# A change to a kernel

A Trainium2 kernel in raw Bass. Each change is traced through the code before it is run; then its result is given, and at the end why.

## The inputs

From the reference program:

~~~python
D_MODEL = 1024
BATCH = 1
SEQ = 256
DEPTH = 2
N_EVEN = (DEPTH + 1) // 2
N_ODD = DEPTH // 2
EPS = 1e-6
CONF_WIDTH = D_MODEL // 2
CONF_KERNEL = 31
LRU_WIDTH = D_MODEL // 2
LRU_HEADS = 8
LRU_HEAD_DIM = LRU_WIDTH // LRU_HEADS
LRU_CONV = 4
LRU_C = 8.0
AB_IN = 2 * CONF_WIDTH + 2 * LRU_WIDTH
AB_OUT = CONF_WIDTH + LRU_WIDTH
ML_HEADS = 8
ML_V_DIM = D_MODEL
ML_HEAD_V = ML_V_DIM // ML_HEADS
ML_HEAD_QK = ML_HEAD_V // 2
ML_QK_DIM = ML_HEADS * ML_HEAD_QK
ML_CHUNK = 64
ML_IN = 2 * ML_QK_DIM + 2 * ML_V_DIM + 2 * ML_HEADS
D_FF = int(math.ceil(8 * D_MODEL / 3 / 256)) * 256
GRID_W = 64
CTX_LEN = 256
N_Q_HEADS = 8
N_KV_HEADS = 2
GQA_GROUP = N_Q_HEADS // N_KV_HEADS
HEAD_DIM = 64
WINDOW = 128
ATT_BLOCK = 128
ROPE_BASE = 10000.0
Q_DIM = N_Q_HEADS * HEAD_DIM
KV_DIM = N_KV_HEADS * HEAD_DIM
SG_GROUPS = 8
SG_HEAD = 64
SG_WIDTH = SG_GROUPS * SG_HEAD
SG_CHUNK = 128
EVEN_IN = Q_DIM + 2 * KV_DIM + 2 * SG_WIDTH
EVEN_MIX = Q_DIM + SG_WIDTH
CONV_WIDTH = D_MODEL
def setup_inputs(seed=0):
    out = dict(first_inputs(seed))
    for name, value in second_inputs(seed + 1).items():
        if name != "x":
            out[name + "_2"] = value
    return out
def setup_inputs(seed=0):
    import zlib
    import numpy as np
    out = dict(_drawn_inputs(seed))
    spreads = {}
    factors = {'lru_b_a': 8.0,
     'lru_b_x': 8.0,
     'ctx_2': 6.314,
     'c_ctx_2': 2.826,
     'b_ada_2': 2.928,
     'g_norm2_2': 3.016,
     'attn_sink_2': 8.0,
     'g_sgu_2': 6.092,
     'b_spatial_2': 6.629,
     'b_router_group_2': 8.0,
     'b_router_expert_2': 8.0}
    for name, (base, spread) in spreads.items():
        noise = np.random.default_rng([zlib.crc32(name.encode()), seed]).standard_normal(out[name].shape)
        drawn = base * np.exp(spread * noise) if base else spread * noise
        out[name] = __import__('jax').numpy.asarray(drawn.astype(out[name].dtype))
    for name, factor in factors.items():
        out[name] = (out[name] * factor).astype(out[name].dtype)
    return out
~~~

## The kernel

This version passes the check below. Parts that the changes do not touch are left out, as marked.

~~~python
from contextlib import ExitStack
import concourse.bass as bass
from concourse import mybir
F32 = mybir.dt.float32
ALU = mybir.AluOpType
ACT = mybir.ActivationFunctionType
AX = mybir.AxisListType.X
P = 128
D = 1024
KT = D // P
T = 256
TT = T // P
DFF = 2816
FT = DFF // P
CH = 512
RING = 6
SLOT = KT * CH
# ... lines 18 to 23 left out
HEADS = 8
# ... lines 25 to 59 left out
class Turns:
    def __init__(self, engine):
        self.engine, self.given, self.taken = engine, {}, {}
    def give(self, instruction, sem):
        instruction.then_inc(sem, 1)
        self.given[sem] = self.given.get(sem, 0) + 1
    def take(self, sem, n=1):
        self.taken[sem] = self.taken.get(sem, 0) + n
        self.engine.wait_ge(sem, self.taken[sem])
    def own(self, sem, but=0):
        if self.given[sem] > but:
            self.engine.wait_ge(sem, self.given[sem] - but)
def build(nc, a, out):
    with ExitStack() as ctx:
# ... lines 74 to 77 left out
        ring = sb("ring", [P, RING, SLOT])
# ... lines 79 to 81 left out
        work = sb("work", [P, WORK])
# ... lines 83 to 85 left out
        ones = sb("ones", [P, P])
# ... lines 87 to 94 left out
        silu_c = sb("silu_c", [P, KT, 2])
        ada = sb("ada", [P, 2, 48, 2])
        scale_g = sb("scale_g", [P, 5, KT])
        rstd = sb("rstd", [P, T])
# ... lines 99 to 103 left out
        tmp = sb("tmp", [P, 2, T])
        crowd = ctx.enter_context(nc.sbuf_tensor("crowd", [P, 1], mybir.dt.int32))
        ps = ctx.enter_context(nc.psum_tensor("ps", [P, 8, 512], F32))
# ... lines 107 to 112 left out
        def region(at, *shape, n=P):
            size = 1
            for s in shape:
                size *= s
            assert at + size <= WORK
            w = work[0:n, at:at + size]
            if len(shape) == 2:
                return w.rearrange("p (a b) -> p a b", a=shape[0])
            return w
# ... lines 122 to 128 left out
        ones_row = ones[32:33, :]
# ... lines 130 to 135 left out
        den_a = region(6276, HTL, T)
        bx = region(7300, HTL, T)
# ... lines 138 to 143 stand in the diff
        k_m = region(1024, HTL, T)
        v_m = region(2048, TT, D)
# ... lines 146 to 148 left out
        dexp = region(8960, 2, 384)
        pm = region(9728, 2, 384)
# ... lines 151 to 166 left out
        pt = region(9728, 2, 2 * T)
# ... lines 168 to 198 left out
        slot_loaded = [sem(f"slot{s}_loaded") for s in range(RING)]
        tiles_act = sem("tiles_for_act")
        tiles_dve = sem("tiles_for_dve")
        memsets = sem("memsets_done")
        vchain = sem("vector_step_done")
        achain = sem("scalar_step_done")
# ... lines 205 to 211 stand in the diff
                 "k_ctx k_rope_read q_rope_read rotated scores_read maxima exps probs pt_ready att_out logits_read "
                 "router_max router_exp router_done router_gap router_gexp cgate cvalue bgate "
                 "htok_ready chosen_ready crowd_ready").split()
        S = {n: sem(n) for n in names}
# ... lines 216 to 218 left out
        chunks = []
        def chunk(src, nk=KT, cols=CH):
# ... lines 221 to 235 stand in the diff
                    chunk(a["w_ff_down"][l, c, :, k0:k0 + nk, :], nk=nk)
# ... lines 237 to 244 stand in the diff
        chunk(a["w_even_kv"], cols=256)
        for c in range(3):
            chunk(a["w_even"][c])
        for c in range(2):
            chunk(a["w_even_out"][c])
        moe_first = [len(chunks)]
        for n in range(3 * NEXP):
            chunk(None)
        for c in (2, 4, 3, 5, 0, 1):
            chunk(a["w_odd"][c])
        for c in range(2):
            chunk(a["w_odd_out"][c])
        moe_first.append(len(chunks))
# ... lines 258 to 263 stand in the diff
        block = ctx.enter_context(nc.Block())
        @block.tensor
        def _(pe):
# ... lines 267 to 272 stand in the diff
                if owner[b] is not None:
                    pe.wait_ge(*owner[b])
            def close_bank(b, last, full, free, reads=1):
                turn.give(last, full)
                bank_of[full].append(b)
                freed[free] = freed.get(free, 0) + reads
                owner[b] = (free, freed[free])
            def next_bank():
                state["bank"] = (state["bank"] + 1) % 4
                open_bank(state["bank"])
                return state["bank"]
            def stat_bank():
                state["stat"] ^= 1
                open_bank(4 + state["stat"])
                return 4 + state["stat"]
            def next_chunk():
                n = state["chunk"]
                state["chunk"] += 1
                pe.wait_ge(slot_loaded[n % RING], 16 * (n // RING + 1))
                _, nk, cols = chunks[n]
                return n, ring[:, n % RING, 0:nk * cols].rearrange("p (k c) -> p k c", k=nk)
            def release(n, full):
                released[n] = (full, turn.given[full])
            def product(w, m, rhs, full, free, ready=None, nready=KT):
# ... lines 297 to 303 left out
                close_bank(b, last, full, free)
                return b
            def dense(rhs, full, free, ready=None, nready=KT):
                n, w = next_chunk()
                for m in range(w.shape[2] // P):
                    product(w, m, rhs, full, free, ready, nready)
                    ready = None
                release(n, full)
            def stats(n=KT):
                b = stat_bank()
                for k in range(n):
# ... lines 315 to 329 stand in the diff
            close_bank(b, mm(ps[:, b, 0:HALF], ones_row, rowv("g_sgu"), start=True, stop=True),
                       tiles_act, S["rows_spread"])
            b = stat_bank()
            close_bank(b, mm(ps[:, b, 0:8], ones_row, rowv("sink"), start=True, stop=True),
                       tiles_act, S["rows_spread"])
            stats()
            dense(h, tiles_act, S["glu_gate"], S["h_ready"])
# ... lines 337 to 345 stand in the diff
                for g in range(2):
# ... lines 347 to 354 stand in the diff
                last = mm(ps[:, b, 0:T], ones[:], cv[:, j, :], start=(j == 0), stop=(j == HTL - 1))
            close_bank(b, last, tiles_dve, S["ln_mean"])
            stats(HTL)
            def project_norm(src, nready):
                dense(src, tiles_act, S["proj_copied"], S["mixed"], nready)
# ... lines 360 to 366 stand in the diff
                    ng, wg = next_chunk()
                    nu, wu = next_chunk()
                    for m in range(wg.shape[2] // P):
                        gate_bank.append(product(wg, m, h, tiles_act, S["ffn_gate_read"], ready))
                        ready = None
# ... lines 372 to 378 stand in the diff
                        n, w = next_chunk()
                        nk = w.shape[1]
                        for m in range(4):
                            for k in range(k0, k0 + nk):
                                if c == 0 and m == 0:
                                    turn.take(S["hidden"])
                                last = mm(ps[:, m, 0:T], w[:, k - k0, m * P:(m + 1) * P], ff[:, k, :],
                                          start=(k == 0), stop=(k == FT - 1))
                            if k0 + nk == FT:
                                close_bank(m, last, tiles_act, S["proj_copied"])
                        if k0 + nk < FT:
                            turn.give(last, down_part)
# ... lines 391 to 397 stand in the diff
            b = stat_bank()
            for t in range(TT):
# ... lines 400 to 403 left out
            close_bank(b, last, tiles_dve, S["gates_tok"])
            for c in range(2):
                dense(h, tiles_act, S["mo"])
            turn.take(S["gates_tok"])
            b = stat_bank()
# ... lines 409 to 412 left out
            close_bank(b, last, tiles_dve, S["gates_head"])
            for c in range(2):
                n, w = next_chunk()
                for t in range(TT):
                    b = next_bank()
                    for k in range(KT):
                        mm(ps[:, b, :], h[:, k, t * P:(t + 1) * P], w[:, k, :], start=(k == 0), stop=False)
# ... lines 420 to 427 stand in the diff
                last = nc.tensor.transpose(ps[:, b, 8 * t:8 * t + 8], ghead[:, 0, t * P:(t + 1) * P],
                                           ident[0:8, 0:8])
            close_bank(b, last, tiles_dve, S["acol_ready"])
            def head_scores(n):
                b = next_bank()
                close_bank(b, mm(ps[:, b, 0:T], sel8[:, n, :], ghead[:, 2, :], start=True, stop=True),
                           tiles_dve, S["exponents"])
                b = next_bank()
                lo = 64 * (n % 2)
                kk, qq = k_m[lo:lo + 64, n // 2, :], q_m[lo:lo + 64, n // 2, :]
                mm(ps[:, b, 0:T], kk[:, 0:P], qq, start=True, stop=True)
                close_bank(b, mm(ps[:, b, T:T + P], kk[:, P:T], qq[:, P:T], start=True, stop=True),
                           tiles_dve, S["weighted"])
            turn.take(S["gate_expm"])
            turn.take(S["mq"], 4)
# ... lines 443 to 453 stand in the diff
                close_bank(7, mm(ps[:, 7, P:T], ones[:], pm[:, n % 2, T:T + P], start=False, stop=True,
                                 skip_group_check=True), tiles_act, S["den_read"])
                open_bank(6)
                mm(ps[:, 6, 0:T], v_m[:, 0, n * P:(n + 1) * P], pm[:, n % 2, 0:T], start=True, stop=False,
                   skip_group_check=True)
                close_bank(6, mm(ps[:, 6, P:T], v_m[:, 1, n * P:(n + 1) * P], pm[:, n % 2, T:T + P],
                                 start=False, stop=True, skip_group_check=True), tiles_dve, S["head_out"])
            for n in range(HEADS):
                turn.take(S["squares"])
                b = stat_bank()
# ... lines 464 to 470 stand in the diff
            product(w, 0, hc, tiles_act, S["kraw_ready"], S["hc_ready"])
            product(w, 0, h, tiles_act, S["kraw_ready"], S["h_ready"])
            b = next_bank()
            for t in range(4):
                src = hc if t < 2 else h
                for k in range(KT):
                    last = mm(ps[:, b, t * P:(t + 1) * P], src[:, k, (t % 2) * P:(t % 2 + 1) * P],
                              w[:, k, P:2 * P], start=(k == 0), stop=(k == KT - 1))
            close_bank(b, last, tiles_act, S["vals"])
            release(n, tiles_act)
            dense(h, tiles_act, S["qraw_ready"])
# ... lines 482 to 499 left out
            for j in range(HTL):
                b = next_bank()
                close_bank(b, mm(ps[:, b, 0:T], perm[:, 0, :], q_a[:, j, :], start=True, stop=True),
                           tiles_dve, S["q_rope_read"])
            def att_scores(i):
                n, t = i // 2, i % 2
                lo = 64 * (n % 2)
                b = next_bank()
                close_bank(b, mm(ps[:, b, :], q_a[lo:lo + 64, n // 2, t * P:(t + 1) * P], kd[lo:lo + 64, n // 4, :],
                                 start=True, stop=True), tiles_dve, S["scores_read"])
# ... lines 510 to 525 stand in the diff
                    open_bank(b)
                lo = 64 * (n % 2)
                for k in range(4):
                    last = mm(ps[lo:lo + 64, b, t * P:(t + 1) * P], v_a[:, k, 64 * (n // 4):64 * (n // 4) + 64],
                              pt[:, i % 2, k * P:(k + 1) * P], start=(k == 0), stop=(k == 3))
                if i % 4 == 3:
                    close_bank(b, last, tiles_act, S["att_out"])
# ... lines 533 to 602 left out
            def all_tokens(e_, first):
                with pe.Fori(0, NEXP // 2) as i:
                    for e in range(2):
# ... lines 606 to 609 left out
                        mm(ps[:, 3, P:T], ones[:], dg[:, e, P:T], start=True, stop=True).then_inc(e_["row_full"], 1)
                        pe.wait_ge(slot_loaded[slots[0]], 16 * i + loads[0])
                        pe.wait_ge(slot_loaded[slots[1]], 16 * i + loads[1])
# ... lines 613 to 623 left out
                        pe.wait_ge(slot_loaded[slots[2]], 16 * i + loads[2])
# ... lines 625 to 641 left out
            def gathered_tokens(e_, first):
                gather(e_, 0)
                with pe.Fori(0, NEXP // 2) as i:
                    pe.wait_ge(e_["xg_ready"], 2 * i + 2)
                    for e in range(2):
                        slots, loads, (wg, wu, _) = matrices(first, e)
                        for j, w in enumerate((wg, wu)):
                            pe.wait_ge(slot_loaded[slots[j]], 16 * i + loads[j])
# ... lines 650 to 658 left out
                    for e in range(2):
                        slots, loads, (_, _, wd) = matrices(first, e)
                        pe.wait_ge(slot_loaded[slots[2]], 16 * i + loads[2])
# ... lines 662 to 682 left out
            ready = S["h_ready"]
            for free, full in (("cgate", tiles_act), ("cvalue", tiles_dve)) * 2 + (("bgate", tiles_act),) * 2:
                dense(h, full, S[free], ready)
                ready = None
# ... lines 687 to 691 left out
        def _(sp):
            for dst, src in ((vec[:], a["vec"]), (con[:], a["con"]), (misc[32:33, :], a["row"]), (misc[0:8, 0:SELS], a["sel"]), (gw[:], a["gate_w"]),
                             (rw[:], a["router_w"]), (wsp[:], a["w_sp"]), (bsp[:], a["b_sp"])):
                sp.dma_start(dst, src).then_inc(consts_loaded, 16)
            def load(n):
                if n >= RING:
                    sp.wait_ge(*released[n - RING])
                put(n)
            def put(n):
                src, nk, cols = chunks[n]
                sp.dma_start(ring[:, n % RING, 0:nk * cols].rearrange("p (k c) -> p k c", k=nk), src).then_inc(
                    slot_loaded[n % RING], 16)
            def load_experts(l):
# ... lines 705 to 707 left out
                for j, (w, e) in enumerate(order):
                    n = first + j
                    sp.wait_ge(*released[n - RING])
                    sp.dma_start(ring[:, n % RING, :], weights[w][l, e]).then_inc(slot_loaded[n % RING], 16)
                sp.wait_ge(S["crowd_ready"], l + 1)
                most = sp.value_load(crowd[0:1, 0:1])
                def rest(done):
                    with sp.Fori(0, NEXP // 2 - 1) as i:
                        for j, (w, e) in enumerate(order):
                            s_, per, at = done(w, e)
                            sp.wait_ge(s_, per * i + at)
                            slot = (first + j) % RING
                            sp.dma_start(ring[:, slot, :], weights[w][l, 2 * i + (2 + e)]).then_inc(
# ... lines 721 to 739 left out
        def _(pool):
            for dst, value in ((ones[:], 1.0), (bd[:], 0.0), (cpad[:, :, 0:CK - 1], 0.0), (rpad[:, :, 0:LK - 1], 0.0),
                               (eps[:], EPS), (zeros[:], 0.0)):
                nc.gpsimd.memset(dst, value).then_inc(memsets, 1)
        @block.scalar
        def _(act):
            turn = Turns(act)
            where = iter(bank_of[tiles_act])
            def A(out_, in_, f, bias=0.0, scale=1.0, **kw):
                return nc.scalar.activation(out_, in_, f, bias=bias, scale=scale, **kw)
            def tile():
                turn.take(tiles_act)
                return ps[:, next(where), :]
            def squares(src, ready=None, n=KT):
                for k in range(n):
                    if ready is not None:
                        turn.take(ready)
                    turn.give(A(sq[:, k, :], src[:, k, :], ACT.Square), S["squares"])
# ... lines 758 to 765 stand in the diff
                for half in range(2):
                    act.dma_start(bd[64 * half:64 * half + 64, g, :, 64 * half:64 * half + 64],
                                  a["lru_w"][g, half]).then_inc(blocks_loaded, 16)
            act.wait_ge(consts_loaded, 16 * 8)
            turn.give(A(silu_c[:], v("c").rearrange("p (a b) -> p a b", b=2), ACT.Sigmoid), S["c_sigmoid"])
            turn.give(A(sgu_g[:], tile()[:, 0:HALF], ACT.Copy), S["rows_spread"])
            turn.give(A(sink[:], tile()[:, 0:8], ACT.Copy), S["rows_spread"])
# ... lines 773 to 776 left out
            for j in range(HTL):
                turn.give(A(sgate[:, j, :], tile()[:, 0:T], ACT.Sigmoid, bias=b_in[:, 4 + j:5 + j]), S["glu_gate"])
            for j in range(HTL):
                turn.give(A(rpad[:, j, LK - 1:], tile()[:, 0:T], ACT.Identity, bias=b_in[:, 12 + j:13 + j]),
                          S["rec_in"])
# ... lines 782 to 789 stand in the diff
            turn.take(S["lam_abs"])
            turn.give(A(lamt[:, 4:8], lamt[:, 0:4], ACT.Exp, scale=-1.0), achain)
            turn.own(achain)
            turn.give(A(lamt[:, 8:12], lamt[:, 4:8], ACT.Ln, bias=1.0), S["lam_ln"])
            turn.take(S["lam_rate"])
            turn.own(S["lru_gate"])
            for j in range(HTL):
                last = A(th[:, j, :], th[:, j, :], ACT.Tanh, scale=lamt[:, 16 + j:17 + j])
# ... lines 798 to 824 stand in the diff
            for j in range(HTL):
                turn.give(A(q_m[:, j, :], tile()[:, 0:T], ACT.Identity, bias=mb[:, j:j + 1]), S["mq"])
            turn.take(S["kb_scaled"])
            for j in range(HTL):
                turn.give(A(k_m[:, j, :], tile()[:, 0:T], ACT.Identity, bias=lamt[:, 20 + j:21 + j], scale=0.125),
                          S["mk"])
            for j in range(KT):
                turn.give(A(so[:, j, :], tile()[:, 0:T], ACT.Sigmoid, bias=mb[:, 8 + j:9 + j]), S["mo"])
            turn.take(S["f_abs"])
            turn.give(A(ghead[:, 2, :], ghead[:, 2, :], ACT.Exp, scale=-1.0), achain)
            turn.own(achain)
            turn.give(A(ghead[:, 2, :], ghead[:, 2, :], ACT.Ln, bias=1.0), S["f_ln"])
# ... lines 837 to 860 stand in the diff
            squares(ctxr)
            norm_root(D, root_c)
            squares(x, S["x_ready"])
            norm_root(D)
            for s in range(2):
                turn.give(A(kraw[:, s, :], tile()[:, 0:T], ACT.Copy), S["kraw_ready"])
            turn.give(A(v_a[:], tile().rearrange("p (a b) -> p a b", a=4), ACT.Copy), S["vals"])
            for j in range(HTL):
                turn.give(A(q_a[:, j, :], tile()[:, 0:T], ACT.Copy), S["qraw_ready"])
# ... lines 870 to 873 left out
            for kv in range(2):
                turn.give(A(kd[:, kv, 0:T], tile()[:, 0:T], ACT.Copy), S["k_ctx"])
# ... lines 876 to 878 left out
            turn.own(S["z_sq"])
            turn.give(A(small[:, 6:8], small[:, 4:6], ACT.Sqrt, bias=eps[:], scale=1.0 / HALF), S["z_root"])
            def att_exp(i):
                turn.take(S["maxima"])
                turn.give(A(pexp[:, i % 2, :], sm[:, i % 2, :], ACT.Exp, bias=small[:, 10 + i % 2:11 + i % 2],
                            accum_out=small[:, 12 + i % 2:13 + i % 2]), achain)
# ... lines 885 to 895 stand in the diff
                squares(x, S["x_added"])
                norm_root(D)
            latent_norm()
            def experts(l):
                e_ = E[l]
                for t in range(TT):
                    turn.take(S["router_max"])
                    turn.give(A(rt[:, 5, 0:4], lg[:, t, 0:4], ACT.Exp, bias=small[:, 20:21],
# ... lines 904 to 911 left out
                with act.If(most > CAP):
                    with act.Fori(0, NEXP // 2) as i:
                        for e in range(2):
                            act.wait_ge(e_["row_full"], 2 * i + e + 1)
                            A(gb[:, e, :], ps[:, 3, 0:T], ACT.Copy).then_inc(e_["row_copied"], 1)
# ... lines 917 to 919 left out
                with act.Else():
                    def slots_in(pair):
                        for b in range(2):
                            act.wait_ge(e_["gathered"], 2 * pair + b + 1)
                            A(xg[:, 4 * b:4 * b + 4, :], ps[:, 2 + b, :].rearrange("p (a b) -> p a b", a=4),
                              ACT.Copy).then_inc(e_["xg_ready"], 1)
                    slots_in(0)
                    with act.Fori(0, NEXP // 2) as i:
# ... lines 928 to 931 left out
                        for b in range(2):
                            act.wait_ge(e_["turned"], 2 * i + b + 1)
                            A(yt[:, b * 512:(b + 1) * 512], ps[:, 2 + b, :], ACT.Copy).then_inc(e_["yt_ready"], 1)
# ... lines 935 to 946 left out
        def _(dve):
# ... lines 948 to 951 left out
            def step(instruction, signal=vchain):
                turn.give(instruction, signal)
                turn.own(signal)
            def tile():
                turn.take(tiles_dve)
                return ps[:, next(where), :]
            def stt(out_, in0, scalar, in1, op0, op1):
                return V.scalar_tensor_tensor(out=out_, in0=in0, scalar=scalar, in1=in1, op0=op0, op1=op1)
            def inverse_root(src=root):
                turn.take(S["roots"])
                step(V.reciprocal(rstd[:], src[:]))
# ... lines 963 to 974 stand in the diff
            dve.wait_ge(consts_loaded, 16 * 8)
            step(stt(lamt[:, 0:4], v("lam"), -1.0, v("lam"), ALU.mult, ALU.max), S["lam_abs"])
            step(V.tensor_scalar(lamt[:, 20:24], v("ml_b")[:, 4:8], 0.125, None, ALU.mult), S["kb_scaled"])
            turn.take(S["c_sigmoid"])
            step(V.tensor_tensor(silu_c[:], silu_c[:], v("c").rearrange("p (a b) -> p a b", b=2), ALU.mult),
                 S["silu_c"])
# ... lines 981 to 1005 left out
            step(V.tensor_scalar(lamt[:, 16:20], lamt[:, 12:16], LRU_C / 2, None, ALU.mult), S["lam_rate"])
# ... lines 1007 to 1017 left out
            for j in range(HTL):
                turn.give(V.tensor_tensor_scan(den_a[:, j, :], th[:, j, :], bx[:, j, :], 0.0, ALU.mult, ALU.add),
                          vchain)
            turn.own(vchain)
            turn.take(S["gelu_in"], HTL)
            step(V.tensor_tensor(ymix[:, HTL:KT, :], den_a[:], gin[:], ALU.mult))
            step(V.tensor_scalar(tmp[:, 0, :], tile()[:, 0:T], 1.0 / HALF, None, ALU.mult), S["ln_mean"])
            for j in range(HTL):
                step(V.tensor_tensor(cv[:, j, :], cv[:, j, :], tmp[:, 0, :], ALU.subtract), S["ln_centred"])
            inverse_root()
            for j in range(HTL):
                step(stt(cv[:, j, :], cv[:, j, :], v("ln_g")[:, j:j + 1], rstd[:], ALU.mult, ALU.mult))
                step(V.tensor_scalar(cv[:, j, :], cv[:, j, :], v("ln_b")[:, j:j + 1], None, ALU.add), S["ln_normed"])
# ... lines 1031 to 1036 stand in the diff
                for m in range(FT):
                    turn.take(S["ffn_sig"])
# ... lines 1039 to 1044 stand in the diff
            step(V.tensor_copy(gtok[:], tile()[:, 0:32].rearrange("p (a b) -> p a b", a=TT)), S["gates_tok"])
            step(V.tensor_copy(ghead[:, 0:2, :], tile()[0:8].rearrange("p (a b) -> p a b", a=2)), S["gates_head"])
            step(stt(ghead[:, 2, :], ghead[:, 1, :], -1.0, ghead[:, 1, :], ALU.mult, ALU.max), S["f_abs"])
            turn.take(S["f_ln"])
            step(stt(ghead[:, 1, :], ghead[:, 1, :], 0.0, ghead[:, 2, :], ALU.min, ALU.subtract))
            step(V.tensor_tensor_scan(ghead[:, 3, :], ghead[:, 1, :], zeros[0:8, 0:T], 0.0, ALU.add, ALU.add))
            step(V.tensor_tensor(ghead[:, 0, :], ghead[:, 0, :], ghead[:, 3, :], ALU.subtract), S["gate_a"])
            step(V.tensor_tensor_scan(ghead[:, 2, :], ghead[:, 0, :], ghead[:, 0, :], 0.0, ALU.max, ALU.max))
            step(V.tensor_tensor(ghead[:, 3, :], ghead[:, 3, :], ghead[:, 2, :], ALU.add), S["gate_m"])
            step(V.tensor_copy(acol[:], tile()[:, 0:16].rearrange("p (a b) -> p a b", a=TT)), S["acol_ready"])
            def exponents(n):
                big = tile()
                step(stt(darg[:, n % 2, 0:T], big[:, 0:T], acol[:, 0, n:n + 1], tri, ALU.subtract, ALU.max))
# ... lines 1058 to 1070 stand in the diff
                step(V.tensor_tensor(y_m[:, n, :], tile()[:, 0:T], tmp[:, 1, :], ALU.mult), S["head_out"])
            turn.take(S["mo"], KT)
            for n in range(HEADS):
                turn.take(S["head_roots"])
                step(V.reciprocal(sq[:, n, :], sq[:, n, :]))
# ... lines 1076 to 1094 stand in the diff
                src = tile()
                step(V.tensor_tensor(rope_t[:, 0, :], src[:, 0:T], cos, ALU.mult))
                step(V.tensor_tensor(rope_t[:, 1, :], src[:, T:2 * T], sin, ALU.mult), S["k_rope_read"])
                step(V.tensor_tensor(kd[:, kv, T:2 * T], rope_t[:, 0, :], rope_t[:, 1, :], ALU.add))
            turn.take(S["qraw_ready"], HTL)
            for j in range(HTL):
                step(V.tensor_tensor(rope_t[:, 1, :], tile()[:, 0:T], sin, ALU.mult), S["q_rope_read"])
                step(V.tensor_tensor(rope_t[:, 0, :], q_a[:, j, :], cos, ALU.mult))
                step(V.tensor_tensor(q_a[:, j, :], rope_t[:, 0, :], rope_t[:, 1, :], ALU.add),
                     S["rotated"] if j == HTL - 1 else vchain)
# ... lines 1105 to 1114 left out
            for t in range(TT):
                step(stt(z_a[:, t, :], zc[:, t, :], small[:, 8 + t:9 + t], sgu_g[:], ALU.mult, ALU.mult),
                     S["z_normed"] if t == TT - 1 else vchain)
            def att_max(i):
                n, t, c = i // 2, i % 2, i % 2
                step(stt(sm[:, c, :], tile(), 0.125, window[:, t, :], ALU.mult, ALU.add), S["scores_read"])
# ... lines 1121 to 1130 stand in the diff
                                     ALU.add))
# ... lines 1132 to 1137 stand in the diff
            def add_to_x(src, k, l, part):
                step(stt(x[:, k, :], src, ada[:, l, 8 * part + k, 0:1], x[:, k, :], ALU.mult, ALU.add), S["x_added"])
            def one_hot(dst, values, top, n):
                step(V.tensor_scalar(rt[:, 0, 0:n], values, top, None, ALU.is_equal))
                step(V.tensor_tensor_scan(rt[:, 1, 0:n], rt[:, 0, 0:n], zeros[:, 0:n], 0.0, ALU.add, ALU.add))
                step(stt(dst, rt[:, 1, 0:n], 1.0, rt[:, 0, 0:n], ALU.is_equal, ALU.mult))
# ... lines 1144 to 1266 left out
        def _(sp):
            sp.wait_ge(S["h_ready"], h_count[0])
# ... lines 1269 to 1336 left out
    arrays["w_ada"] = np.stack([tiled(w) for w in g["w_ada_2"]])
# ... lines 1338 to 1384 left out
~~~

## The check

Each version is built for the chip and then run in the instruction-level simulator with its race detector on. The run must end, and the outputs must be finite and agree with the reference within bounds. A version can fail by a data race, a semaphore race, a deadlock, NaN or inf, wrong values, a read of memory that it has not written, or a refusal by the build. The simulator fills memory that was never written with NaN and refuses most reads of bytes that still belong to an earlier tile.

## Change 1, to the kernel above

~~~diff
--- before.py
+++ after.py
@@ -138,6 +138,7 @@
         cv = region(8324, HTL, T)
         ymix = region(9348, KT, T)
         ff = region(0, FT, T)
+        made = region(FT * T + 4 * T, 2, 2 * 512).rearrange("p a (w c) -> p a w c", w=2)
         sgt = region(FT * T, 2, T)
         fft = region(FT * T + 2 * T, 2, T)
         q_m = region(0, HTL, T)
@@ -205,7 +206,7 @@
         down_part = sem("down_part_done")
         out_stored = sem("out_stored")
         names = ("rows_spread c_sigmoid silu_c ada_raw squares roots x_ready x_added h_ready hc_ready glu_gate glu "
-                 "rec_in gelu_in lru_conv lru_gate lam_abs lam_ln lam_rate lru_tanh lru_root conf_conv ln_mean "
+                 "rec_in gelu_in lru_conv ada_made lru_gate lam_abs lam_ln lam_rate lru_tanh lru_root conf_conv ln_mean "
                  "ln_centred ln_normed ln_sigmoid mixed proj_copied ffn_sig ffn_gate_read hidden kb_scaled mq mk mo mv "
                  "gates_tok gates_head f_abs f_ln gate_a gate_m gate_expm acol_ready exponents decays weighted absden "
                  "den_read head_out head_roots kraw_ready vals qraw_ready u_gelu z_gelu z_centred z_sq z_root z_normed "
@@ -221,15 +222,17 @@
             chunks.append((src, nk, cols))
         for c in (1, 0, 3, 2):
             chunk(a["ab_w_in"][c])
-        for c in range(12):
-            chunk(a["w_ada"][0, c])
         for c in range(2):
             chunk(a["ab_w_out"][c])
+        ada_chunks = []
         def ffn_chunks(l):
             for c in range(6):
                 n = min(CH, DFF - c * CH)
                 chunk(a["w_ff_gate"][l, c, :, :, 0:n], cols=n)
                 chunk(a["w_ff_up"][l, c, :, :, 0:n], cols=n)
+                for i in range(2):
+                    ada_chunks.append(len(chunks))
+                    chunk(a["w_ada"][l, 2 * c + i])
             for c in range(2):
                 for k0 in range(0, FT, KT):
                     nk = min(KT, FT - k0)
@@ -237,8 +240,6 @@
         ffn_chunks(0)
         for c in (0, 1, 4, 5, 2, 3):
             chunk(a["ml_w_in"][c])
-        for c in range(12):
-            chunk(a["w_ada"][1, c])
         for c in range(2):
             chunk(a["ml_w_out"][c])
         ffn_chunks(1)
@@ -258,6 +259,8 @@
         for n in range(3 * NEXP):
             chunk(None)
         released = {}
+        def conditions(l, c):
+            return 2 if l == 0 and c < 4 else 1
         bank_of = {tiles_act: [], tiles_dve: []}
         h_count = []
         gate_bank = []
@@ -267,6 +270,7 @@
             turn = Turns(pe)
             freed = {}
             owner = [None] * 8
+            made_so_far = [0]
             state = {"chunk": 0, "bank": 0, "stat": 0}
             mm = nc.tensor.matmul
             def open_bank(b):
@@ -315,15 +319,14 @@
                     turn.take(S["squares"])
                     last = mm(ps[:, b, 0:T], ones[:], sq[:, k, :], start=(k == 0), stop=(k == n - 1))
                 close_bank(b, last, tiles_act, S["roots"])
-            def ada_chunk():
-                n, w = next_chunk()
-                b = stat_bank()
-                for m in range(4):
-                    for k in range(KT):
-                        last = mm(ps[:, b, 2 * m:2 * m + 2], w[:, k, m * P:(m + 1) * P], silu_c[:, k, :],
-                                  start=(k == 0), stop=(k == KT - 1))
-                close_bank(b, last, tiles_act, S["ada_raw"])
-                release(n, tiles_act)
+            def ada_sums(l, c):
+                for w in range(conditions(l, c)):
+                    turn.take(S["ada_made"])
+                    b = stat_bank()
+                    for m in range(4):
+                        last = mm(ps[:, b, 2 * m:2 * m + 2], made[:, c % 2, w, m * P:(m + 1) * P], ones[:, 0:2],
+                                  start=True, stop=True)
+                    close_bank(b, last, tiles_act, S["ada_raw"])
             pe.wait_ge(consts_loaded, 16 * 8)
             pe.wait_ge(memsets, 6)
             b = stat_bank()
@@ -337,9 +340,6 @@
             dense(h, tiles_dve, S["glu"])
             dense(h, tiles_act, S["rec_in"])
             dense(h, tiles_act, S["gelu_in"])
-            turn.take(S["silu_c"])
-            for c in range(2):
-                ada_chunk()
             pe.wait_ge(blocks_loaded, 64)
             for j in range(HTL):
                 turn.take(S["lru_conv"])
@@ -347,8 +347,6 @@
                     b = next_bank()
                     close_bank(b, mm(ps[:, b, 0:T], bd[:, g, j, :], xr[:, j, :], start=True, stop=True),
                                tiles_act, S["lru_gate"])
-            for c in range(10):
-                ada_chunk()
             b = stat_bank()
             for j in range(HTL):
                 turn.take(S["conf_conv"])
@@ -360,7 +358,7 @@
                 dense(src, tiles_act, S["proj_copied"])
                 stats()
             project_norm(ymix, HTL)
-            def ffn():
+            def ffn(l):
                 stats()
                 ready = S["h_ready"]
                 for c in range(6):
@@ -372,7 +370,17 @@
                         product(wu, m, h, tiles_dve, S["hidden"])
                     release(ng, tiles_dve)
                     release(nu, tiles_dve)
+                    for i in range(2):
+                        made_so_far[0] += conditions(l, 2 * c + i)
+                        released[state["chunk"]] = (S["ada_made"], made_so_far[0])
+                        state["chunk"] += 1
+                    if c:
+                        ada_sums(l, 2 * c - 2)
+                        ada_sums(l, 2 * c - 1)
                 for c in range(2):
+                    if c:
+                        ada_sums(l, 10)
+                        ada_sums(l, 11)
                     for b in range(4):
                         open_bank(b)
                     for k0 in range(0, FT, KT):
@@ -391,7 +399,7 @@
                         release(n, down_part if k0 + nk < FT else tiles_act)
                 state["bank"] = 3
                 stats()
-            ffn()
+            ffn(0)
             stats()
             dense(h, tiles_act, S["mq"], S["h_ready"])
             dense(h, tiles_act, S["mk"])
@@ -420,8 +428,6 @@
                     last = mm(ps[:, b, :], ones_row, rowv("v_b")[:, c * CH:(c + 1) * CH], start=False, stop=True)
                     close_bank(b, last, tiles_act, S["mv"])
                 release(n, tiles_act)
-            for c in range(4):
-                ada_chunk()
             turn.take(S["gate_a"])
             b = stat_bank()
             for t in range(TT):
@@ -443,11 +449,11 @@
             turn.take(S["mk"], 4)
             turn.take(S["mv"], 4)
             head_scores(0)
+            head_scores(1)
             for n in range(HEADS):
-                if n + 1 < HEADS:
-                    head_scores(n + 1)
-                ada_chunk()
                 turn.take(S["weighted"])
+                if n + 2 < HEADS:
+                    head_scores(n + 2)
                 open_bank(7)
                 mm(ps[:, 7, T:2 * T], sel8[:, n, :], ghead[:, 3, :], start=True, stop=True)
                 mm(ps[:, 7, 0:T], ones[:], pm[:, n % 2, 0:T], start=True, stop=False, skip_group_check=True)
@@ -464,7 +470,7 @@
                 close_bank(b, mm(ps[:, b, 0:T], ones[:], sq[:, n, :], start=True, stop=True),
                            tiles_act, S["head_roots"])
             project_norm(y_m, KT)
-            ffn()
+            ffn(1)
             stats()
             stats()
             n, w = next_chunk()
@@ -510,16 +516,21 @@
             turn.take(S["k_ctx"], 2)
             turn.take(S["vals"])
             turn.take(S["rotated"])
-            att_scores(0)
-            for i in range(2 * HEADS):
-                if i + 1 < 2 * HEADS:
-                    att_scores(i + 1)
-                n, t = i // 2, i % 2
+            def att_turn(i):
                 turn.take(S["probs"])
                 b = stat_bank()
                 for k in range(4):
                     last = nc.tensor.transpose(ps[:, b, k * P:(k + 1) * P], pexp[:, i % 2, k * P:(k + 1) * P], ident)
                 close_bank(b, last, tiles_act, S["pt_ready"])
+            att_scores(0)
+            att_scores(1)
+            att_turn(0)
+            for i in range(2 * HEADS):
+                if i + 2 < 2 * HEADS:
+                    att_scores(i + 2)
+                if i + 1 < 2 * HEADS:
+                    att_turn(i + 1)
+                n, t = i // 2, i % 2
                 turn.take(S["pt_ready"])
                 b = 6 + (n // 2) % 2
                 if i % 4 == 0:
@@ -758,8 +769,9 @@
             def norm_root(count, to=root):
                 turn.give(A(to[:], tile()[:, 0:T], ACT.Sqrt, bias=eps[:], scale=1.0 / count), S["roots"])
             def ada_out(l, c):
-                turn.give(A(ada[:, l, 4 * c:4 * c + 4, :], tile()[:, 0:8].rearrange("p (a b) -> p a b", a=4),
-                            ACT.Copy), S["ada_raw"])
+                for w in range(conditions(l, c)):
+                    turn.give(A(ada[:, l, 4 * c:4 * c + 4, w], tile()[:, 0:8].rearrange("p (a b) -> p a b", b=2)[:, :, 0],
+                                ACT.Copy), S["ada_raw"])
             act.dma_start(x[:], a["x"]).then_inc(x_loaded, 16)
             act.wait_ge(memsets, 6)
             for g in range(2):
@@ -782,8 +794,6 @@
             for j in range(HTL):
                 turn.give(A(gin[:, j, :], tile()[:, 0:T], ACT.Gelu_apprx_tanh, bias=b_in[:, 8 + j:9 + j]),
                           S["gelu_in"])
-            for c in range(2):
-                ada_out(0, c)
             for j in range(HTL):
                 turn.give(A(th[:, j, :], tile()[:, 0:T], ACT.Sigmoid, bias=v("b_a")[:, j:j + 1]), S["lru_gate"])
                 turn.give(A(bx[:, j, :], tile()[:, 0:T], ACT.Sigmoid, bias=v("b_x")[:, j:j + 1]), S["lru_gate"])
@@ -798,27 +808,31 @@
                 turn.give(last, S["lru_tanh"])
             turn.own(S["lru_tanh"])
             turn.give(A(den_a[:], th[:], ACT.Sqrt), S["lru_root"])
-            for c in range(2, 12):
-                ada_out(0, c)
             squares(cv, S["ln_centred"], HTL)
             norm_root(HALF)
             for j in range(HTL):
                 turn.take(S["ln_normed"])
                 turn.give(A(sgate[:, j, :], cv[:, j, :], ACT.Sigmoid), S["ln_sigmoid"])
-            def project_norm():
+            def project_norm(l=None):
                 for m in range(KT):
+                    if m == KT // 2 and l is not None:
+                        ada_out(l, 10)
+                        ada_out(l, 11)
                     turn.give(A(h[:, m, :], tile()[:, 0:T], ACT.Copy), S["proj_copied"])
                     turn.own(S["proj_copied"])
                     turn.give(A(sq[:, m, :], h[:, m, :], ACT.Square), S["squares"])
                 norm_root(D)
-            def ffn():
+            def ffn(l):
                 squares(x, S["x_ready"])
                 norm_root(D)
                 for m in range(FT):
                     turn.give(A(sgt[:, m % 2, :], tile()[:, 0:T], ACT.Sigmoid), S["ffn_sig"])
-                project_norm()
+                    if (m % 4 == 3 or m == FT - 1) and m > 3:
+                        ada_out(l, 2 * (m // 4) - 2)
+                        ada_out(l, 2 * (m // 4) - 1)
+                project_norm(l)
             project_norm()
-            ffn()
+            ffn(0)
             squares(x, S["x_ready"])
             norm_root(D)
             mb = v("ml_b")
@@ -837,24 +851,22 @@
             for c in range(2):
                 for t in range(TT):
                     turn.give(A(v_m[:, t, c * CH:(c + 1) * CH], tile(), ACT.Copy), S["mv"])
-            for c in range(4):
-                ada_out(1, c)
             turn.take(S["gate_m"])
             turn.give(A(ghead[:, 3, :], ghead[:, 3, :], ACT.Exp, scale=-1.0), S["gate_expm"])
             def decay(n):
                 turn.take(S["exponents"])
                 turn.give(A(dexp[:, n % 2, :], darg[:, n % 2, :], ACT.Exp, scale=-1.0), S["decays"])
             decay(0)
+            decay(1)
             for n in range(HEADS):
-                if n + 1 < HEADS:
-                    decay(n + 1)
-                ada_out(1, 4 + n)
+                if n + 2 < HEADS:
+                    decay(n + 2)
                 turn.give(A(absd[:, n % 2, :], tile()[:, 0:T], ACT.Abs), S["absden"])
             squares(y_m, S["head_out"])
             for n in range(HEADS):
                 turn.give(A(sq[:, n, :], tile()[:, 0:T], ACT.Sqrt, bias=eps[:], scale=1.0 / P), S["head_roots"])
             project_norm()
-            ffn()
+            ffn(1)
             turn.own(S["roots"])
             act.dma_start(ctxr[:], a["ctx"]).then_inc(ctx_loaded, 16)
             act.wait_ge(ctx_loaded, 16)
@@ -885,11 +897,16 @@
                 turn.own(achain)
                 turn.give(A(small[:, 14 + i % 2:15 + i % 2], sink[:, i // 2:i // 2 + 1], ACT.Exp,
                             bias=small[:, 10 + i % 2:11 + i % 2]), S["exps"])
+            def att_turned(i):
+                turn.give(A(pt[:, i % 2, :], tile(), ACT.Copy), S["pt_ready"])
             att_exp(0)
+            att_exp(1)
+            att_turned(0)
             for i in range(2 * HEADS):
+                if i + 2 < 2 * HEADS:
+                    att_exp(i + 2)
                 if i + 1 < 2 * HEADS:
-                    att_exp(i + 1)
-                turn.give(A(pt[:, i % 2, :], tile(), ACT.Copy), S["pt_ready"])
+                    att_turned(i + 1)
                 if i % 4 == 3:
                     turn.give(A(mix[:, i // 4, :], tile()[:, 0:T], ACT.Copy), S["att_out"])
             def latent_norm():
@@ -963,12 +980,17 @@
             def pre_norm(g):
                 inverse_root()
                 for k in range(KT):
-                    step(stt(h[:, k, :], x[:, k, :], g[:, k:k + 1], rstd[:], ALU.mult, ALU.mult), S["h_ready"])
+                    turn.give(stt(h[:, k, :], x[:, k, :], g[:, k:k + 1], rstd[:], ALU.mult, ALU.mult), S["h_ready"])
             def post_norm(g):
                 inverse_root()
-                for k in range(KT):
-                    step(stt(tmp[:, k % 2, :], h[:, k, :], g[:, k:k + 1], rstd[:], ALU.mult, ALU.mult))
-                    step(V.tensor_tensor(x[:, k, :], x[:, k, :], tmp[:, k % 2, :], ALU.add), S["x_ready"])
+                for k in range(KT + 1):
+                    if k < KT:
+                        turn.give(stt(h[:, k, :], h[:, k, :], g[:, k:k + 1], rstd[:], ALU.mult, ALU.mult), vchain)
+                    if k:
+                        turn.own(vchain, k < KT)
+                        turn.give(V.tensor_tensor(x[:, k - 1, :], x[:, k - 1, :], h[:, k - 1, :], ALU.add),
+                                  S["x_ready"])
+                turn.own(S["x_ready"])
             def gain(name, l):
                 return v(name)[:, 8 * l:8 * l + 8]
             dve.wait_ge(memsets, 6)
@@ -1031,6 +1053,22 @@
             for j in range(HTL):
                 turn.take(S["ln_sigmoid"])
                 step(V.tensor_tensor(ymix[:, j, :], cv[:, j, :], sgate[:, j, :], ALU.mult), S["mixed"])
+            def ada_make(l, c):
+                n = ada_chunks[12 * l + c]
+                slot = ring[:, n % RING, :].rearrange("p (k c) -> p k c", k=KT)
+                if 12 * l + c >= 2:
+                    turn.take(S["ada_raw"], conditions(l, c - 2) if c >= 2 else 1)
+                dve.wait_ge(slot_loaded[n % RING], 16 * (n // RING + 1))
+                ws = range(conditions(l, c))
+                for k in range(KT):
+                    for w in ws:
+                        to, by = made[:, c % 2, w, :], silu_c[:, k, w:w + 1]
+                        if k:
+                            turn.own(vchain, len(ws) - 1)
+                            last = stt(to, slot[:, k, :], by, to, ALU.mult, ALU.add)
+                        else:
+                            last = V.tensor_scalar(to, slot[:, k, :], by, None, ALU.mult)
+                        turn.give(last, S["ada_made"] if k == KT - 1 else vchain)
             def ffn(l):
                 post_norm(gain("post_mix_g", l))
                 pre_norm(gain("pre_ffn_g", l))
@@ -1039,6 +1077,9 @@
                     step(V.tensor_tensor(fft[:, m % 2, :], ps[:, next(gates), 0:T], sgt[:, m % 2, :], ALU.mult),
                          S["ffn_gate_read"])
                     step(V.tensor_tensor(ff[:, m, :], tile()[:, 0:T], fft[:, m % 2, :], ALU.mult), S["hidden"])
+                    if m % 4 == 3 or m == FT - 1:
+                        ada_make(l, 2 * (m // 4))
+                        ada_make(l, 2 * (m // 4) + 1)
                 post_norm(gain("post_ffn_g", l))
             ffn(0)
             pre_norm(gain("pre_mix_g", 1))
@@ -1058,13 +1099,13 @@
                 step(stt(darg[:, n % 2, T:T + P], big[:, P:T], acol[:, 1, n:n + 1], tri[:, 0:P],
                          ALU.subtract, ALU.max), S["exponents"])
                 return tile()
-            following = exponents(0)
+            scores = [exponents(0), exponents(1)]
             for n in range(HEADS):
-                scores = following
-                if n + 1 < HEADS:
-                    following = exponents(n + 1)
                 turn.take(S["decays"])
-                step(V.tensor_tensor(pm[:, n % 2, :], scores[:, 0:384], dexp[:, n % 2, :], ALU.mult), S["weighted"])
+                step(V.tensor_tensor(pm[:, n % 2, :], scores[n][:, 0:384], dexp[:, n % 2, :], ALU.mult),
+                     S["weighted"])
+                if n + 2 < HEADS:
+                    scores.append(exponents(n + 2))
                 turn.take(S["absden"])
                 step(V.tensor_tensor(tmp[:, 0, :], ps[:, 7, T:2 * T], absd[:, n % 2, :], ALU.max), S["den_read"])
                 step(V.reciprocal(tmp[:, 1, :], tmp[:, 0, :]))
@@ -1076,19 +1117,24 @@
                 step(stt(y_m[:, n, :], y_m[:, n, :], v("head_g")[:, n:n + 1], sq[:, n, :], ALU.mult, ALU.mult))
                 step(V.tensor_tensor(y_m[:, n, :], y_m[:, n, :], so[:, n, :], ALU.mult), S["mixed"])
             ffn(1)
-            turn.take(S["ada_raw"], 24)
+            turn.take(S["ada_raw"], 6)
             bias = v("b_ada").rearrange("p (l m) -> p l m", l=2)
-            for w in range(2):
-                step(V.tensor_tensor(ada[:, :, :, w], ada[:, :, :, w], bias, ALU.add))
+            step(V.tensor_tensor(ada[:, :, :, 0], ada[:, :, :, 0], bias, ALU.add))
+            step(V.tensor_tensor(ada[:, 0, 0:16, 1], ada[:, 0, 0:16, 1], bias[:, 0, 0:16], ALU.add))
             for i, (l, part, w, g) in enumerate(((0, 1, 0, "g_norm1"), (0, 1, 1, "g_norm1"), (0, 4, 0, "g_norm2"),
                                                  (1, 1, 0, "g_norm1"), (1, 4, 0, "g_norm2"))):
                 step(stt(scale_g[:, i, :], ada[:, l, 8 * part:8 * part + 8, w], 1.0, gain(g, l), ALU.add, ALU.mult))
             def modulated_norm(dst, src, which, l, part, w, ready, from_root=root):
                 inverse_root(from_root)
-                for k in range(KT):
-                    step(stt(tmp[:, k % 2, :], src[:, k, :], scale_g[:, which, k:k + 1], rstd[:], ALU.mult, ALU.mult))
-                    step(V.tensor_scalar(dst[:, k, :], tmp[:, k % 2, :], ada[:, l, 8 * part + k, w:w + 1], None,
-                                         ALU.add), ready)
+                for k in range(KT + 1):
+                    if k < KT:
+                        turn.give(stt(dst[:, k, :], src[:, k, :], scale_g[:, which, k:k + 1], rstd[:],
+                                      ALU.mult, ALU.mult), vchain)
+                    if k:
+                        turn.own(vchain, k < KT)
+                        turn.give(V.tensor_scalar(dst[:, k - 1, :], dst[:, k - 1, :],
+                                                  ada[:, l, 8 * part + k - 1, w:w + 1], None, ALU.add), ready)
+                turn.own(ready)
             modulated_norm(hc, ctxr, 1, 0, 0, 1, S["hc_ready"], root_c)
             modulated_norm(h, x, 0, 0, 0, 0, S["h_ready"])
             for kv in range(2):
@@ -1121,10 +1167,7 @@
                 step(V.tensor_reduce(small[:, 16 + c:17 + c], sm[:, c, :], AX, ALU.max))
                 step(V.tensor_scalar(small[:, 10 + c:11 + c], small[:, 16 + c:17 + c], sink[:, n:n + 1], -1.0,
                                      ALU.max, ALU.mult), S["maxima"])
-            att_max(0)
-            for i in range(2 * HEADS):
-                if i + 1 < 2 * HEADS:
-                    att_max(i + 1)
+            def att_probs(i):
                 c = i % 2
                 turn.take(S["exps"])
                 step(V.tensor_tensor(small[:, 18 + c:19 + c], small[:, 12 + c:13 + c], small[:, 14 + c:15 + c],
@@ -1132,6 +1175,14 @@
                 step(V.reciprocal(small[:, 18 + c:19 + c], small[:, 18 + c:19 + c]))
                 step(V.tensor_scalar(pexp[:, c, :], pexp[:, c, :], small[:, 18 + c:19 + c], None, ALU.mult),
                      S["probs"])
+            att_max(0)
+            att_max(1)
+            att_probs(0)
+            for i in range(2 * HEADS):
+                if i + 2 < 2 * HEADS:
+                    att_max(i + 2)
+                if i + 1 < 2 * HEADS:
+                    att_probs(i + 1)
             turn.take(S["u_gelu"], HTL)
             for j in range(HTL):
                 step(V.tensor_tensor(mix[:, HTL + j, :], tile()[:, 0:T], u_a[:, j, :], ALU.mult), S["mixed"])
~~~

### Trace

1. The hunks in order.
   - `made` is a new view at `FT * T + 4 * T`, shaped [2, 2, 512].
   - `ada_made` is a new semaphore name.
   - The 24 `w_ada` chunks move into `ffn_chunks`, two after each gate/up pair, and `ada_chunks` records them.
   - `conditions(l, c)` is new.
   - PE: `ada_chunk` becomes `ada_sums` (stat banks 4 and 5), and `ffn(l)` releases ada chunks on `ada_made`.
   - PE: head scores and attention scores run two ahead, with `att_turn` split out.
   - ACT: `ada_out` writes one condition per tile. Its calls move into `ffn(l)` and `project_norm(l)`. `decay` and `att_exp` run two ahead.
   - DVE: `pre_norm`, `post_norm` and `modulated_norm` have looser waits, and the last two work in place.
   - DVE: `ada_make` is new. `exponents`, `att_max` and `att_probs` are reordered.
   - DVE: the final take of `ada_raw` goes from 24 to 6, and the bias add is split.

2. Space and neighbours of `made`. It starts at 26·256 = 6656 and holds 2·2·512 = 2048 elements, so it ends at 8704. `sgt` is 5632..6144 and `fft` is 6144..6656, so neither is touched. It covers parts of `den_a`, `bx` and `cv` (8324..). Are those still live? `ymix` (9348 on) was built from them, and the first `ada_make` runs after `post_norm` takes `roots`, which follows the projection of `ymix`. They are dead by then.

3. Does the ring stall? In an FFN group c the chunks are n (gate), n+1 (up), n+2 and n+3 (ada). Loading n+6 waits for `released[n]`, and n+8 waits for `released[n+2] = (S["ada_made"], made_so_far)`. PE advances `state["chunk"]` past the ada chunks, so numbering stays aligned with `ada_chunks`. DVE waits on `slot_loaded[n % RING], 16 * (n // RING + 1)`, the same form PE uses. For l=0 the made counts run 2, 4, 6, 8, 9, ..., 16. DVE raises `ada_made` once per condition at k = 7, so each release follows the last read of the slot. No cycle appears: group c+1's gate and up need only the older group's slots.

4. Tile order on ACT. PE group c closes 4 gate banks, then for c ≥ 1 the sums of ada chunks 2c−2 and 2c−1. ACT at m = 7 calls `ada_out(l, 0)` and `ada_out(l, 1)`. At m = 21, which is group 5 with two tiles, it calls 8 and 9. Between the down halves PE closes 10 and 11, and ACT takes them at m == 4 in `project_norm(l)`. The sequences agree at both ends and in the middle.

5. Reuse of `made[:, c % 2]`. Before making chunk c, DVE takes the `ada_raw` increments of chunk c−2, which follow PE's reads. Within the accumulation, `turn.own(vchain, len(ws) - 1)` with two conditions waits for all but the newest, so the value `to` from the prior k has landed. With one condition it waits for all. This respects the Trainium skill's VectorE warning that program order does not make a same-engine read-after-write safe.

6. Now the `ada_raw` account on DVE, since `take` accumulates: `self.taken[sem] = self.taken.get(sem, 0) + n`, then `wait_ge` on the total.
   - Increments: `ada_out` gives one per condition. For l=0, chunks 0..3 give 2 each (8) and chunks 4..11 give 1 each (8), so 16. For l=1 there are 12. The total is 28.
   - Takes in `ada_make`, l=0: c = 0 and 1 take none. c = 2..5 take `conditions(0, 0..3)` = 2 each, so 8. c = 6..11 take 1 each, so 6. Running total 14.
   - Takes, l=1: c = 0 and 1 take 1 each, giving 16. c = 2..11 take 1 each, giving 26.
   - After `ffn(1)`: `turn.take(S["ada_raw"], 6)` makes the total 32, so the instruction is a wait for at least 32.

7. Could another giver supply four more? The old code took 24 in one call, and the old `ada_out` gave exactly 24 (12 for l=0, and 4 + 8 for l=1). So old giver and taker balanced with nothing outside them. In the new code `ada_out` is called only from the FFN loop (m = 7, 11, 15, 19, 21, giving chunks 0..9) and from `project_norm(l)` (chunks 10 and 11), once per layer. The mixers' `project_norm()` passes no l, so it adds none. PE closes the same 28 banks and does not increment this semaphore. The remaining increments number 28 − 26 = 2, not 6. The value stops at 28 and the wait for 32 cannot be met.

8. What follows from that stop: DVE never reaches `modulated_norm`, so `hc_ready` and the following `h_ready` never come. PE blocks at the first `product(w, 0, hc, ...)`, and ACT blocks on `kraw_ready` tiles. Nothing in the blocked engines raises `ada_raw`.

9. Could anything fail earlier? `post_norm` writes `h` in place. ACT's squares of the projection finished before `roots`, and the add one step behind uses `own(vchain, k < KT)`, which covers the k−1 product. `pre_norm` drops its own-wait, but PE consumes through `h_ready`, whose wait is per increment. These close.

10. Head loop, n = 0. PE issues scores 0 and 1, takes `weighted`, then issues scores 2, reusing the two banks of head 0 guarded by their owners. DVE does `exponents(0)`, `exponents(1)`, the product for 0, `exponents(2)`, then takes `absden`. ACT does decays 0, 1 and 2, then the absolute value of 0. `darg[:, 0]` is rewritten only after `decays` was taken. `pm[:, n % 2]` is rewritten only after the bank 6 tile of n−1 was taken, which follows PE's earlier reads. At n = 7 no extra scores are issued on any engine. It agrees throughout.

11. The attention loop lies behind the stopped wait, but briefly: `pt[:, (i+1) % 2]` is rewritten after the tile of `att_turn(i+1)`, which PE issues after value matmuls i−1. The Trainium skill states that matmuls complete in program order, so that is covered.

12. Weighing: the only fault found is the threshold of 32 against 28 increments. It is independent of schedule, and the earlier layers reach it cleanly. The forecast is that DVE waits for ever after the second FFN, PE and ACT wait behind it, and the run does not end.

Verdict before the run: it deadlocks (chance of passing: 3 in 100).

### Result

The version failed with a data race.

~~~text
RaceCondition: Single-core race (core 0)
READ(work) without proper synchronization with prior op WRITE(work) which is DVE instruction #244, but this READ is only synchronized with DVE instructions through #243.
Prior Instruction I-6410 : DVE TensorScalarPtr wait:S[vector_step_done]>=181 out=[dt.float32@work_set+7168:[[12080, 128], [1, 512]]] in=[dt.float32@ring_set+11264:[[24576, 128], [1, 512]], dt.float32@silu_c_set+13:[[16, 128], [1, 1]], dt.float32@work_set+7168:[[12080, 128], [1, 512]]] op0=AluOpType.mult reverse0=False op1=AluOpType.add reverse1=False apply_transpose=False is_tensor_scalar_addr=False is_scalar_tensor_tensor=True is_tensor_tensor_scan=False negate_second_output=False  update:S[vector_step_done]++1
Current Instruction I-6414 : DVE TensorScalarPtr wait:S[vector_step_done]>=182 out=[dt.float32@work_set+7168:[[12080, 128], [1, 512]]] in=[dt.float32@ring_set+11776:[[24576, 128], [1, 512]], dt.float32@silu_c_set+15:[[16, 128], [1, 1]], dt.float32@work_set+7168:[[12080, 128], [1, 512]]] op0=AluOpType.mult reverse0=False op1=AluOpType.add reverse1=False apply_transpose=False is_tensor_scalar_addr=False is_scalar_tensor_tensor=True is_tensor_tensor_scan=False negate_second_output=False  update:S[ada_made]++1
~~~

## Trying a fix

The message's current instruction, I-6414, waits for `vector_step_done` at 182; its scalar is `silu_c` element 15 and it updates `ada_made`: k = 7, w = 1. It reads the sum at work 7168 that I-6410 (element 13, k = 6, w = 1) writes. I-6410 raises `vchain` to 183. The k = 7, w = 0 instruction raises `ada_made` instead, so `turn.own(vchain, len(ws) - 1)`, added by the change, still computes 183 − 1 = 182. Step 5 counts that newest instruction as if it had raised `vchain`. A repair can drop the allowance to 0 for w = 1 at k = 7, leaving `ada_made`'s counts alone. The norms' products all raise `vchain`, so their one-step allowances hold. Steps 6 and 7 found the hidden second fault: 26 + 6 = 32 against 28 increments of `ada_raw`; the final take must be 2.

~~~diff
--- before.py
+++ after.py
@@ -1065,5 +1065,5 @@
                         to, by = made[:, c % 2, w, :], silu_c[:, k, w:w + 1]
                         if k:
-                            turn.own(vchain, len(ws) - 1)
+                            turn.own(vchain, len(ws) - 1 - w * (k == KT - 1))
                             last = stt(to, slot[:, k, :], by, to, ALU.mult, ALU.add)
                         else:
@@ -1118,5 +1118,5 @@
                 step(V.tensor_tensor(y_m[:, n, :], y_m[:, n, :], so[:, n, :], ALU.mult), S["mixed"])
             ffn(1)
-            turn.take(S["ada_raw"], 6)
+            turn.take(S["ada_raw"], 2)
             bias = v("b_ada").rearrange("p (l m) -> p l m", l=2)
             step(V.tensor_tensor(ada[:, :, :, 0], ada[:, :, :, 0], bias, ALU.add))
~~~

At k = 7 the w = 1 instruction now waits for 183, after its own k = 6 sum; w = 0 keeps 182, and chunks with one condition keep an allowance of 0. The final take totals 28, equal to 16 + 12 increments, so DVE can enter the norms. No memory or release count changes. The remaining risk is a fault in the head or attention reordering, or in left-out views that overlap `made`; the printed orders agree. Chance of passing: 88 in 100.

The patched version passed the check.

The pass confirms both edits together in the simulator, though not on a chip. It does not show separately that 6 would have hung. The patch cures both faults: the second condition's last step gains the missing wait and nothing more, and the final take equals the increments left. The vector loop gives up no allowed overlap. A plain `turn.own(vchain)` at k = 7 would also do, but would order the first condition's step more than needed.

## Why change 1 failed

An allowance of "all but one" leaves the newest increment of the counted semaphore out of the wait. In this loop it is right only while the instruction that gave that increment is one whose result is not needed. At k = 7 the w = 0 step raises `ada_made`, so the increment left out is that of the needed k = 6 sum. The Trainium skill's VectorE page gives the rule beneath: program order does not make a same-engine read-after-write safe. The old `ada_chunk` summed on PE, so the ada sums needed no such wait. That page also measured one intervening Vector instruction removing stale reads, and one stands between these two here, so harm on a chip is unclear. The second rule is that `take` adds up, so its total may not pass the increments ever given.

The trace in hindsight. Step 5 went wrong. It said `turn.own(vchain, len(ws) - 1)` "waits for all but the newest, so the value `to` from the prior k has landed", and assumed that every step in the loop increments `vchain`. It did not run the last trip, though `S["ada_made"] if k == KT - 1 else vchain` is printed just below. Step 12's claim that the earlier layers reach the wait for 32 cleanly falls with it: the race comes at the first chunk with two conditions, l = 0, c = 0, slot 8 % 6 = 2.

The second fault in steps 6 to 8 recounts correctly, and the patched version, whose takes total 28, passed. The deadlock itself was not run, because the race ended the run first.

To carry over. Where a wait threshold is "all but n" of a semaphore, list which semaphore each instruction in the loop increments, and run the last trip, where a different signal may make the allowance one too large.
